# A change to a kernel

A Trainium2 kernel in Tile. Each change is traced through the code before it is run; then its result is given, and at the end why.

## The inputs

From the reference program:

~~~python
D_MODEL = 2048
BATCH = 1
SEQ = 256
DEPTH = 1
ATTN_WIDTH = D_MODEL // 2
CONV_WIDTH = D_MODEL - ATTN_WIDTH
HEAD_DIM = 128
N_HEADS = ATTN_WIDTH // HEAD_DIM
IN_COLS = 3 * ATTN_WIDTH + 2 * CONV_WIDTH
BLOCK = 256
TOP_BLOCKS = 3
Q_CHUNK = 16
CONV_K = 31
N_BUCKETS = 32
MAX_DISTANCE = 128
N_GROUPS = 4
EXPERTS_PER_GROUP = 8
N_EXPERTS = N_GROUPS * EXPERTS_PER_GROUP
EXPERT_TOP_K = 2
D_EXPERT = 256
PLE_DIM = 256
ALPHA = (2 * DEPTH) ** 0.25
BETA = (8 * DEPTH) ** -0.25
LN_EPS = 1e-5
kernel_name = "hymba_moba_conformer_hmoe_deepnorm"
_drawn_inputs = setup_inputs
def setup_inputs(seed: int = 0) -> dict:
    key = jax.random.key(seed)
    ks = jax.random.split(key, 24)
    f32 = jnp.float32
    nrm = lambda k, shape, s: jax.random.normal(k, shape, f32) * s
    return {
        "x": nrm(ks[0], (BATCH, SEQ, D_MODEL), 1.0),
        "p": nrm(ks[1], (DEPTH, BATCH, SEQ, PLE_DIM), 1.0),
        "w_in": nrm(ks[2], (DEPTH, D_MODEL, IN_COLS), D_MODEL ** -0.5),
        "conv_w": nrm(ks[3], (DEPTH, CONV_K, CONV_WIDTH), CONV_K ** -0.5),
        "conv_b": nrm(ks[4], (DEPTH, CONV_WIDTH), 0.02),
        "conv_ln_g": 1.0 + nrm(ks[5], (DEPTH, CONV_WIDTH), 0.02),
        "conv_ln_b": nrm(ks[6], (DEPTH, CONV_WIDTH), 0.02),
        "w_out": nrm(ks[7], (DEPTH, ATTN_WIDTH + CONV_WIDTH, D_MODEL), BETA * D_MODEL ** -0.5),
        "rel_bias": nrm(ks[8], (N_BUCKETS, N_HEADS), 0.5),
        "ln1_g": 1.0 + nrm(ks[9], (DEPTH, D_MODEL), 0.02),
        "ln1_b": nrm(ks[10], (DEPTH, D_MODEL), 0.02),
        "router_g_w": nrm(ks[11], (DEPTH, D_MODEL, N_GROUPS), D_MODEL ** -0.5),
        "router_g_b": nrm(ks[12], (DEPTH, N_GROUPS), 0.01),
        "router_e_w": nrm(ks[13], (DEPTH, D_MODEL, N_EXPERTS), D_MODEL ** -0.5),
        "router_e_b": nrm(ks[14], (DEPTH, N_EXPERTS), 0.01),
        "expert_w_gu": nrm(ks[15], (DEPTH, N_EXPERTS, D_MODEL, 2 * D_EXPERT), D_MODEL ** -0.5),
        "expert_w_down": nrm(ks[16], (DEPTH, N_EXPERTS, D_EXPERT, D_MODEL), BETA * D_EXPERT ** -0.5),
        "ln2_g": 1.0 + nrm(ks[17], (DEPTH, D_MODEL), 0.02),
        "ln2_b": nrm(ks[18], (DEPTH, D_MODEL), 0.02),
        "ple_w": nrm(ks[19], (DEPTH, PLE_DIM, D_MODEL), 0.5 * PLE_DIM ** -0.5),
        "ple_gate_w": nrm(ks[20], (DEPTH, D_MODEL, D_MODEL), D_MODEL ** -0.5),
    }
def setup_inputs(seed=0):
    import zlib
    import numpy as np
    out = dict(_drawn_inputs(seed))
    spreads = {}
    factors = {'conv_b': 3.532,
     'conv_ln_g': 6.003,
     'conv_ln_b': 5.896,
     'router_g_b': 6.491,
     'router_e_b': 5.383,
     'ln2_g': 2.909,
     'ln2_b': 2.928}
    for name, (base, spread) in spreads.items():
        noise = np.random.default_rng([zlib.crc32(name.encode()), seed]).standard_normal(out[name].shape)
        drawn = base * np.exp(spread * noise) if base else spread * noise
        out[name] = __import__('jax').numpy.asarray(drawn.astype(out[name].dtype))
    for name, factor in factors.items():
        out[name] = (out[name] * factor).astype(out[name].dtype)
    return out
~~~

## The kernel

This version passes the check below.

~~~python
from contextlib import ExitStack, contextmanager
import numpy as np
import concourse.bass as bass
import concourse.tile as tile
from concourse import mybir
from concourse._compat import with_exitstack
F32 = mybir.dt.float32
F32R = mybir.dt.float32r
I32 = mybir.dt.int32
AF = mybir.ActivationFunctionType
ALU = mybir.AluOpType
AX = mybir.AxisListType
SP = mybir.EngineType.SP
P = 128
T = 256
NT = 2
D = 2048
KT = D // P
NH = 8
CT = 8
CONV_K = 31
NE = 32
EPG = 8
NG = 4
CH = 512
NCH = D // CH
NB = 32
EPS = 1e-5
ALPHA = 2.0 ** 0.25
SCALE = P ** -0.5
RING = 6
STATIC = (0,)
N_DENSE = 3
BLOCKS = (((15, 32), (3, 128)), ((7, 64), (19, 32)), ((4, 128), (9, 64)),
          ((23, 32), (5, 128)), ((11, 64), (6, 128)), ((13, 64), (27, 32)))
SIDE_EVERY = 4
CONV_LATE = 600
CNORM_AT, CNORM_LATE = 4, 400
PLE_LATE = 0
WSB = 3
def _t5_bucket(n):
    n = np.maximum(n, 0)
    me = NB // 2
    nf = np.maximum(n, me).astype(np.float32)
    large = me + (np.log(nf / np.float32(me)) / np.log(128 / me) * (NB - me)).astype(np.int32)
    large = np.minimum(large, NB - 1)
    return np.where(n < me, n, large)
def _constants():
    cols, where = [], {}
    def put(name, a):
        full = np.zeros((P, a.shape[1]), np.float32)
        full[: a.shape[0]] = a
        where[name] = (sum(c.shape[1] for c in cols), a.shape[1])
        cols.append(full)
    p = np.arange(P)
    put("ident", np.eye(P))
    put("ones", np.ones((P, P)))
    put("tri", (p[:, None] < p[None, :]).astype(np.float32))
    put("st64", (p[:, None] % 64 == np.arange(64)[None]).astype(np.float32))
    put("st32", (p[:, None] % 32 == np.arange(32)[None]).astype(np.float32))
    put("iota", np.tile(np.arange(P), (P, 1)))
    put("descg", np.tile(NG - np.arange(NG), (P, 1)))
    put("desce", np.tile(NE - np.arange(NE), (P, 1)))
    e = np.arange(NE)
    st = np.isin(e, STATIC)
    kmul = np.where(st, 0, NE)
    kadd = np.where(st, -1 - e, NE - 1 - e)
    put("kmul", np.tile(kmul, (P, 1)))
    put("kadd", np.tile(kadd, (P, 1)))
    put("kmulc", kmul[:, None])
    put("kaddc", kadd[:, None])
    put("ecol", e[:, None])
    put("anti", np.eye(P)[::-1])
    put("avg", np.full((P, P), 1.0 / (CT * P)))
    i = np.arange(384)
    dist = 255 - i
    oh = np.zeros((NB + 1, 384), np.float32)
    oh[_t5_bucket(dist), i] = (dist >= 0)
    oh[NB] = dist < 0
    put("bucket", oh)
    return np.concatenate(cols, 1).astype(np.float32), where
_CONST, _CW = _constants()
_CE = _CW["anti"][0]
_SMALLS = (("convw", CT * CONV_K), ("convb", CT), ("clng", CT), ("clnb", CT), ("relb", NH),
           ("rw", KT * 36), ("rb", 36), ("g1c", KT), ("b1c", KT), ("pT", 2 * T))
_SW, _o = {}, 0
for _n, _s in _SMALLS:
    _SW[_n] = (_o, _s)
    _o += _s
_SN = _o
_SE = _SW["rw"][0]
_RN = _SW["pT"][0] - _SE
@with_exitstack
def tile_trunk(ctx, tc, xT, x, smalls, consts, win_m, win_v, wout, lnrows,
               gu, dn, plew, wgate, out):
    nc = tc.nc
    PE, ACT, DVE, POOL = nc.tensor, nc.scalar, nc.vector, nc.gpsimd
    @contextmanager
    def later(off):
        p = tc.cur_priority
        tc.cur_priority = p + off
        yield
        tc.cur_priority = p
    base = ctx.enter_context(tc.tile_pool(name="base", bufs=1))
    ringp = ctx.enter_context(tc.tile_pool(name="ring", bufs=RING))
    ps = ctx.enter_context(tc.tile_pool(name="ps", bufs=1, space=bass.MemoryType.PSUM))
    dram = ctx.enter_context(tc.tile_pool(name="dram", bufs=1, space=bass.MemoryType.DRAM))
    wsp = ctx.enter_context(tc.tile_pool(name="ws", bufs=WSB))
    rp = ctx.enter_context(tc.tile_pool(name="rp", bufs=1, side="right"))
    NC1 = _CE
    cst = base.tile([P, NC1], F32, name="cst")
    z = [base.tile([P, D], F32, name=f"z{t}") for t in range(NT)]
    epsc = base.tile([P, 1], F32, name="epsc")
    DVE.memset(epsc, EPS)
    stM, stA, stB = ExitStack(), ExitStack(), ExitStack()
    mp = stM.enter_context(tc.tile_pool(name="mp", bufs=1, side="right"))
    ap = stA.enter_context(tc.tile_pool(name="ap", bufs=1))
    cst2 = ap.tile([P, _CONST.shape[1] - NC1], F32, name="cst2")
    sml = ap.tile([P, _SE], F32, name="sml")
    def C(name):
        o, n = _CW[name]
        return cst[:, o:o + n] if o < NC1 else cst2[:, o - NC1:o - NC1 + n]
    def S_(name):
        o, n = _SW[name]
        return sml[:, o:o + n]
    def pst(shape, name, tag):
        return ps.tile(shape, F32, tag=tag, bufs={"g": 4, "d": 2, "x": 2}[tag], name=name)
    def load(src, name):
        t = ringp.tile([P, D], F32, tag="ring", name=name)
        nc.sync.dma_start(t, src)
        return t
    def split(src, h, l):
        ACT.copy(h, src)
        DVE.tensor_tensor(l, src, h.bitcast(F32), op=ALU.subtract)
    def wsplit(src, name):
        h = wsp.tile([P, CH], F32R, tag="wh", name=f"{name}h")
        l = wsp.tile([P, CH], F32R, tag="wl", name=f"{name}l")
        split(src, h, l)
        return h, l
    def mm3(o, lh, ll, rh, rl, start, stop):
        PE.matmul(o, lh, rh, start=start, stop=False)
        PE.matmul(o, lh, rl, start=False, stop=False)
        PE.matmul(o, ll, rh, start=False, stop=stop)
    def rstd_of(var, r, tmp):
        ACT.activation(r, var, AF.Sqrt, bias=epsc, scale=1.0)
        DVE.reciprocal(r, r)
        DVE.tensor_scalar(tmp, var, EPS, None, op0=ALU.add)
        DVE.tensor_tensor(tmp, tmp, r, op=ALU.mult)
        DVE.tensor_tensor(tmp, tmp, r, op=ALU.mult)
        DVE.tensor_scalar(tmp, tmp, -0.5, 1.5, op0=ALU.mult, op1=ALU.add)
        DVE.tensor_tensor(r, r, tmp, op=ALU.mult)
    xstage = [load(xT[i], f"xT{i}") for i in range(2)]
    xh = [ap.tile([P, 8, T], F32R, name=f"xh{i}") for i in range(2)]
    xl = [ap.tile([P, 8, T], F32R, name=f"xl{i}") for i in range(2)]
    for i in range(2):
        for q in range(4):
            qs = slice(2 * q, 2 * q + 2)
            split(xstage[i].rearrange("p (k t) -> p k t", k=8)[:, qs], xh[i][:, qs], xl[i][:, qs])
    def X(kt):
        return xh[kt // 8][:, kt % 8], xl[kt // 8][:, kt % 8]
    mixh = [mp.tile([P, T], F32R, name=f"mixh{i}") for i in range(KT)]
    mixl = [mp.tile([P, T], F32R, name=f"mixl{i}") for i in range(KT)]
    def projT(m, name):
        w = load(win_m[m], f"w{name}")
        o = pst([P, CH], f"p{name}", "g")[:, :T]
        for hf in range(4):
            wh, wl = wsplit(w[:, hf * CH:(hf + 1) * CH], f"ws{name}{hf}")
            for k in range(4):
                kt = hf * 4 + k
                a, b = X(kt)
                mm3(o, wh[:, k * P:(k + 1) * P], wl[:, k * P:(k + 1) * P], a, b, kt == 0, kt == KT - 1)
        return o
    ypad = CONV_K - 1
    yall = ap.tile([P, CT, T], F32, tag="yall", name="yall")
    cw = S_("convw").rearrange("p (c k) -> p c k", c=CT)
    for c in range(CT):
        pa = projT(24 + c, f"a{c}")
        if c == 0:
            nc.sync.dma_start(sml, smalls[:, :_SE])
            nc.sync.dma_start(cst, consts[:, :NC1])
            nc.sync.dma_start(cst2, consts[:, NC1:])
        pg = projT(32 + c, f"g{c}")
        u = ap.tile([P, ypad + T], F32, tag="u", bufs=CT, name=f"u{c}")
        sg = ap.tile([P, T], F32, tag="sg", bufs=2, name=f"sg{c}")
        POOL.memset(u[:, :ypad], 0.0)
        ACT.activation(sg, pg, AF.Sigmoid)
        DVE.tensor_tensor(u[:, ypad:], pa, sg, op=ALU.mult)
        y = yall[:, c]
        with later(CONV_LATE):
            DVE.tensor_scalar(y, u[:, 0:T], cw[:, c, 0:1], S_("convb")[:, c:c + 1], op0=ALU.mult, op1=ALU.add)
            for k in range(1, CONV_K):
                DVE.scalar_tensor_tensor(y, u[:, k:k + T], cw[:, c, k:k + 1], y, op0=ALU.mult, op1=ALU.add)
    v = [ap.tile([P, NH * P], F32, name=f"v{t}") for t in range(NT)]
    for c in range(2):
        o = [pst([P, CH], f"pv{c}{t}", "g") for t in range(NT)]
        for g in range(4):
            w = load(win_v[c, g], f"wv{c}{g}")
            for k in range(4):
                kt = g * 4 + k
                wh, wl = wsplit(w[:, k * CH:(k + 1) * CH], f"wsv{c}{kt}")
                a, b = X(kt)
                for t in range(NT):
                    ts_ = slice(t * P, (t + 1) * P)
                    mm3(o[t], a[:, ts_], b[:, ts_], wh, wl, kt == 0, kt == KT - 1)
        for t in range(NT):
            ACT.copy(v[t][:, c * CH:(c + 1) * CH], o[t])
    relm = ap.tile([NB + 1, NH], F32, name="relm")
    DVE.memset(relm, -1e30)
    DVE.tensor_copy(relm[:NB], S_("relb")[:NB])
    wps = pst([P, CH], "wps", "x")
    PE.matmul(wps[:NH, :384], relm, C("bucket")[:NB + 1], start=True, stop=True)
    wsb = ap.tile([NH, 384], F32, name="wsb")
    ACT.copy(wsb, wps[:NH, :384])
    wdr = dram.tile([NH, 384], F32, name="wdr")
    nc.gpsimd.dma_start(wdr, wsb)
    hank = ap.tile([P, NH, T], F32, name="hank")
    wap = wdr[:]
    nc.gpsimd.dma_start(
        hank, bass.AP(tensor=wap.tensor, offset=wap.offset, ap=[[1, P], [384, NH], [1, T]]))
    for i in range(4):
        fp = pst([P, 2, T], f"flip{i}", "x")
        PE.matmul(fp, C("anti"), hank[:, 2 * i:2 * i + 2], start=True, stop=True)
        ACT.copy(hank[:, 2 * i:2 * i + 2], fp)
    biasn = hank
    def conv_norm():
        mean = pst([P, CH], "cmean", "x")[:, :T]
        for c in range(CT):
            PE.matmul(mean, C("avg"), yall[:, c], start=c == 0, stop=c == CT - 1)
        for c in range(CT):
            DVE.tensor_tensor(yall[:, c], yall[:, c], mean, op=ALU.subtract)
        cvar = pst([P, CH], "cvar", "x")[:, :T]
        for c in range(CT):
            sq = ap.tile([P, T], F32, tag="sg", bufs=2, name=f"sq{c}")
            ACT.activation(sq, yall[:, c], AF.Square)
            PE.matmul(cvar, C("avg"), sq, start=c == 0, stop=c == CT - 1)
        crs = ap.tile([P, T], F32, name="crs")
        ctmp = ap.tile([P, T], F32, name="ctmp")
        rstd_of(cvar, crs, ctmp)
        for c in range(CT):
            DVE.tensor_tensor(yall[:, c], yall[:, c], crs, op=ALU.mult)
            cs = ap.tile([P, T], F32, tag="sg", bufs=2, name=f"cs{c}")
            ACT.activation(cs, yall[:, c], AF.Silu, bias=S_("clnb")[:, c:c + 1], scale=S_("clng")[:, c:c + 1])
            split(cs, mixh[NH + c], mixl[NH + c])
    for h in range(NH):
        if h == CNORM_AT:
            with later(CNORM_LATE):
                conv_norm()
        pq = projT(h, f"q{h}")
        pk = projT(NH + h, f"k{h}")
        qT = ap.tile([P, T], F32, tag="qT", bufs=2, name=f"qT{h}")
        kT = ap.tile([P, T], F32, tag="kT", bufs=2, name=f"kT{h}")
        ACT.copy(qT, pq)
        ACT.copy(kT, pk)
        s = pst([P, CH], f"s{h}", "x")
        PE.matmul(s[:, 0:P], qT[:, 0:P], kT[:, 0:P], start=True, stop=True)
        PE.matmul(s[:, P:P + T], qT[:, P:T], kT, start=True, stop=True)
        pr = ap.tile([P, 3 * P], F32, tag="pr", bufs=2, name=f"pr{h}")
        DVE.scalar_tensor_tensor(pr[:, 0:P], s[:, 0:P], SCALE, biasn[:, h, P:T], op0=ALU.mult, op1=ALU.add)
        DVE.scalar_tensor_tensor(pr[:, P:], s[:, P:P + T], SCALE, biasn[:, h], op0=ALU.mult, op1=ALU.add)
        nm = ap.tile([P, 2], F32, tag="nm", bufs=2, name=f"nm{h}")
        DVE.tensor_reduce(nm[:, 0:1], pr[:, 0:P], axis=AX.X, op=ALU.max, negate=True)
        DVE.tensor_reduce(nm[:, 1:2], pr[:, P:], axis=AX.X, op=ALU.max, negate=True)
        sm = ap.tile([P, 2], F32, tag="sm", bufs=2, name=f"sm{h}")
        ACT.activation(pr[:, 0:P], pr[:, 0:P], AF.Exp, bias=nm[:, 0:1], accum_out=sm[:, 0:1])
        ACT.activation(pr[:, P:], pr[:, P:], AF.Exp, bias=nm[:, 1:2], accum_out=sm[:, 1:2])
        DVE.reciprocal(sm, sm)
        DVE.tensor_scalar(pr[:, 0:P], pr[:, 0:P], sm[:, 0:1], None, op0=ALU.mult)
        DVE.tensor_scalar(pr[:, P:], pr[:, P:], sm[:, 1:2], None, op0=ALU.mult)
        tp = pst([P, CH], f"tp{h}", "x")
        for i in range(3):
            PE.transpose(tp[:, i * P:(i + 1) * P], pr[:, i * P:(i + 1) * P], C("ident"))
        pt = ap.tile([P, 3 * P], F32, tag="pt", bufs=2, name=f"pt{h}")
        ACT.copy(pt, tp[:, :3 * P])
        av = pst([P, CH], f"av{h}", "d")[:, :T]
        hs = slice(h * P, (h + 1) * P)
        PE.matmul(av, v[0][:, hs], pt[:, 0:T], start=True, stop=False)
        PE.matmul(av[:, P:], v[1][:, hs], pt[:, T:], start=False, stop=True)
        split(av, mixh[h], mixl[h])
    stA.close()
    bp = stB.enter_context(tc.tile_pool(name="bp", bufs=1))
    rw = bp.tile([P, _RN], F32, name="rw")
    nc.sync.dma_start(rw, smalls[:, _SE:_SE + _RN])
    def R_(name):
        o, n = _SW[name]
        return rw[:, o - _SE:o - _SE + n]
    for t in range(NT):
        nc.sync.dma_start(z[t], x[t * P:(t + 1) * P])
    lng = bp.tile([P, D], F32, name="lng")
    lnb = bp.tile([P, D], F32, name="lnb")
    nc.sync.dma_start(lng, lnrows[0:1].to_broadcast([P, D]))
    nc.sync.dma_start(lnb, lnrows[1:2].to_broadcast([P, D]))
    st1 = [bp.tile([P, NCH, 6], F32, name=f"st1{t}") for t in range(NT)]
    rw3 = R_("rw").rearrange("p (k n) -> p k n", k=KT)
    gW = bp.tile([P, KT, 36], F32, name="gW")
    bW = bp.tile([P, KT, 36], F32, name="bW")
    DVE.tensor_tensor(gW, rw3, R_("g1c").unsqueeze(2).to_broadcast([P, KT, 36]), op=ALU.mult)
    DVE.tensor_tensor(bW, rw3, R_("b1c").unsqueeze(2).to_broadcast([P, KT, 36]), op=ALU.mult)
    gbs = bp.tile([P, 2, 36], F32, name="gbs")
    DVE.tensor_reduce(gbs[:, 0], gW.rearrange("p k n -> p n k"), axis=AX.X, op=ALU.add)
    DVE.tensor_reduce(gbs[:, 1], bW.rearrange("p k n -> p n k"), axis=AX.X, op=ALU.add)
    gbp = pst([P, 2, 36], "gbp", "x")
    PE.matmul(gbp[:, 0], C("ones"), gbs[:, 0], start=True, stop=True)
    PE.matmul(gbp[:, 1], C("ones"), gbs[:, 1], start=True, stop=False)
    PE.matmul(gbp[:, 1], C("ones")[0:1], R_("rb")[0:1], start=False, stop=True)
    gb = bp.tile([P, 2, 36], F32, name="gb")
    ACT.copy(gb, gbp)
    def stats(zt, st, c):
        DVE.bn_stats(st[:, c], zt[:, c * CH:(c + 1) * CH])
    lgp = pst([P, CH], "lgp", "g")[:, :T]
    for c in range(NCH):
        o = [pst([P, CH], f"po{c}{t}", "g") for t in range(NT)]
        for gi, g in enumerate((2, 3, 0, 1)):
            w = load(wout[c, g], f"wo{c}{g}")
            for k in range(4):
                kt = g * 4 + k
                wh, wl = wsplit(w[:, k * CH:(k + 1) * CH], f"wso{c}{kt}")
                for t in range(NT):
                    ts_ = slice(t * P, (t + 1) * P)
                    mm3(o[t], mixh[kt][:, ts_], mixl[kt][:, ts_], wh, wl,
                        gi == 0 and k == 0, gi == 3 and k == 3)
        zT = bp.tile([P, 4, T], F32, tag="zT", bufs=2, name=f"zT{c}")
        for t in range(NT):
            cs = slice(c * CH, (c + 1) * CH)
            DVE.scalar_tensor_tensor(z[t][:, cs], z[t][:, cs], ALPHA, o[t], op0=ALU.mult, op1=ALU.add)
            stats(z[t], st1[t], c)
            tp = pst([P, 4, P], f"zp{t}{c}", "x")
            for k in range(4):
                kt = c * 4 + k
                PE.transpose(tp[:, k], z[t][:, kt * P:(kt + 1) * P], C("ident"))
            ACT.copy(zT[:, :, t * P:(t + 1) * P], tp)
        for k in range(4):
            kt = c * 4 + k
            PE.matmul(lgp[:36], gW[:, kt], zT[:, k], start=kt == 0, stop=kt == KT - 1)
    stM.close()
    hp = ctx.enter_context(tc.tile_pool(name="hp", bufs=1, side="right"))
    def norm_stats(st, pool, name):
        mv = pool.tile([P, 2], F32, name=f"mv{name}")
        DVE.bn_aggr(mv, st)
        r = pool.tile([P, 1], F32, name=f"r{name}")
        tmp = pool.tile([P, 1], F32, name=f"rt{name}")
        rstd_of(mv[:, 1:2], r, tmp)
        return mv, r
    def norm_transpose(zt, t, c, mv, r, g, b, Th, Tl, name):
        cs = slice(c * CH, (c + 1) * CH)
        DVE.scalar_tensor_tensor(zt[:, cs], zt[:, cs], mv[:, 0:1], g[:, cs], op0=ALU.subtract, op1=ALU.mult)
        DVE.scalar_tensor_tensor(zt[:, cs], zt[:, cs], r, b[:, cs], op0=ALU.mult, op1=ALU.add)
        tp = pst([P, 4, P], f"tr{name}{t}{c}", "x")
        for k in range(4):
            kt = c * 4 + k
            PE.transpose(tp[:, k], zt[:, kt * P:(kt + 1) * P], C("ident"))
        split(tp, Th[:, c * 4:c * 4 + 4, t * P:(t + 1) * P], Tl[:, c * 4:c * 4 + 4, t * P:(t + 1) * P])
    mvr = [norm_stats(st1[t], bp, f"n1{t}") for t in range(NT)]
    lgT = bp.tile([36, T], F32, name="lgT")
    ACT.copy(lgT, lgp[:36])
    lps = pst([P, NT, 36], "lps", "x")
    for t in range(NT):
        PE.transpose(lps[:, t], lgT[:, t * P:(t + 1) * P], C("ident")[:36, :36])
    lg = bp.tile([P, NT, 36], F32, name="lg")
    nmu = bp.tile([P, NT], F32, name="nmu")
    for t in range(NT):
        mv, r = mvr[t]
        DVE.tensor_scalar(nmu[:, t:t + 1], mv[:, 0:1], -1.0, None, op0=ALU.mult)
        DVE.scalar_tensor_tensor(lg[:, t], gb[:, 0], nmu[:, t:t + 1], lps[:, t], op0=ALU.mult, op1=ALU.add)
        DVE.scalar_tensor_tensor(lg[:, t], lg[:, t], r, gb[:, 1], op0=ALU.mult, op1=ALU.add)
    G_ = lg[:, :, 0:NG]
    E_ = lg[:, :, NG:]
    def rt(name, n, pool=None):
        return (pool or bp).tile([P, NT, n], F32, name=name)
    def bc(a, n):
        return a.to_broadcast([P, NT, n])
    def cb(name, n):
        return C(name).unsqueeze(1).to_broadcast([P, NT, n])
    def first_max(src, desc, n, name):
        m = rt(f"{name}m", 1)
        DVE.tensor_reduce(m, src, axis=AX.X, op=ALU.max)
        q = rt(f"{name}q", n)
        DVE.tensor_tensor(q, src, bc(m, n), op=ALU.is_equal)
        DVE.tensor_tensor(q, q, cb(desc, n), op=ALU.mult)
        mq = rt(f"{name}mq", 1)
        DVE.tensor_reduce(mq, q, axis=AX.X, op=ALU.max)
        oh = rt(f"{name}oh", n)
        DVE.tensor_tensor(oh, q, bc(mq, n), op=ALU.is_equal)
        return m, oh
    gm, goh = first_max(G_, "descg", NG, "g")
    gd = rt("gd", NG)
    DVE.tensor_tensor(gd, G_, bc(gm, NG), op=ALU.subtract)
    ACT.activation(gd, gd, AF.Exp)
    pg_ = rt("pg_", 1)
    DVE.tensor_reduce(pg_, gd, axis=AX.X, op=ALU.add)
    gmask = rt("gmask", NG)
    DVE.tensor_scalar(gmask, goh, -1.0, 1e30, op0=ALU.add, op1=ALU.mult)
    el = rt("el", NE)
    for t in range(NT):
        DVE.tensor_tensor(el[:, t].rearrange("p (g e) -> p g e", g=NG),
                          E_[:, t].rearrange("p (g e) -> p g e", g=NG),
                          gmask[:, t].unsqueeze(2).to_broadcast([P, NG, EPG]), op=ALU.add)
    m1, oh1 = first_max(el, "desce", NE, "e")
    el2 = rt("el2", NE)
    DVE.tensor_scalar(el2, oh1, -2e30, None, op0=ALU.mult)
    DVE.tensor_tensor(el2, el2, el, op=ALU.add)
    m2, oh2 = first_max(el2, "desce", NE, "f")
    rr = rt("rr", 1)
    DVE.tensor_tensor(rr, m2, m1, op=ALU.subtract)
    ACT.activation(rr, rr, AF.Exp)
    den = rt("den", 1)
    DVE.tensor_scalar(den, rr, 1.0, None, op0=ALU.add)
    DVE.tensor_tensor(den, den, pg_, op=ALU.mult)
    c1 = rt("c1", 1)
    DVE.reciprocal(c1, den)
    c2 = rt("c2", 1)
    DVE.tensor_tensor(c2, c1, rr, op=ALU.mult)
    Aas = rt("Aas", NE)
    DVE.tensor_tensor(Aas, oh1, oh2, op=ALU.add)
    comb = rt("comb", NE, rp)
    cmb2 = rt("cmb2", NE)
    DVE.tensor_tensor(comb, oh1, bc(c1, NE), op=ALU.mult)
    DVE.tensor_tensor(cmb2, oh2, bc(c2, NE), op=ALU.mult)
    DVE.tensor_tensor(comb, comb, cmb2, op=ALU.add)
    cnt = pst([P, CH], "cnt", "x")
    PE.matmul(cnt[:, 0:NE], C("ones"), Aas[:, 0], start=True, stop=False)
    PE.matmul(cnt[:, 0:NE], C("ones"), Aas[:, 1], start=False, stop=True)
    PE.matmul(cnt[:NE, 64:65], Aas[:, 0], C("ones")[:, 0:1], start=True, stop=False)
    PE.matmul(cnt[:NE, 64:65], Aas[:, 1], C("ones")[:, 0:1], start=False, stop=True)
    pos = pst([P, NT, NE], "pos", "x")
    PE.matmul(pos[:, 0], C("tri"), Aas[:, 0], start=True, stop=True)
    PE.matmul(pos[:, 1], C("ones"), Aas[:, 0], start=True, stop=False)
    PE.matmul(pos[:, 1], C("tri"), Aas[:, 1], start=False, stop=True)
    krow = bp.tile([NE, NE], F32, name="krow")
    DVE.tensor_tensor(krow, cnt[:NE, 0:NE], C("kmul")[:NE], op=ALU.mult)
    DVE.tensor_tensor(krow, krow, C("kadd")[:NE], op=ALU.add)
    kcol = bp.tile([NE, 1], F32, name="kcol")
    DVE.tensor_scalar(kcol, cnt[:NE, 64:65], C("kmulc")[:NE], C("kaddc")[:NE], op0=ALU.mult, op1=ALU.add)
    kgt = bp.tile([NE, NE], F32, name="kgt")
    DVE.tensor_scalar(kgt, krow, kcol, None, op0=ALU.is_gt)
    rank = bp.tile([NE, 1], F32, name="rank")
    DVE.tensor_reduce(rank, kgt, axis=AX.X, op=ALU.add)
    perm = bp.tile([NE, NE], F32, name="perm")
    DVE.tensor_scalar(perm, C("iota")[:NE, :NE], rank, None, op0=ALU.is_equal)
    ordp = pst([P, CH], "ordp", "x")
    PE.matmul(ordp[0:1, 0:NE], C("ecol")[:NE], perm, start=True, stop=True)
    order = rp.tile([1, NE], I32, name="order")
    DVE.tensor_copy(order, ordp[0:1, 0:NE])
    pm = rt("pm", NE)
    DVE.tensor_scalar(pm, pos, 1.0, None, op0=ALU.add)
    DVE.tensor_tensor(pm, pm, Aas, op=ALU.mult)
    DVE.tensor_scalar(pm, pm, -1.0, None, op0=ALU.add)
    tps = pst([P, CH], "tps", "x")
    for t in range(NT):
        PE.transpose(tps[:NE, t * P:(t + 1) * P], pm[:, t], C("ident"))
        PE.transpose(tps[:NE, T + t * P:T + (t + 1) * P], comb[:, t], C("ident"))
    tsb = bp.tile([NE, 2 * T], F32, name="tsb")
    ACT.copy(tsb, tps[:NE])
    srt = pst([P, 2, NT, NE], "srt", "x")
    for i in range(2):
        for t in range(NT):
            PE.matmul(srt[:, i, t], tsb[:, i * T + t * P:i * T + (t + 1) * P], perm, start=True, stop=True)
    sc = rp.tile([P, 2, NT, NE], F32, name="sc")
    DVE.tensor_copy(sc, srt)
    poss = sc[:, 0]
    combs = sc[:, 1]
    hTh = hp.tile([P, KT, T], F32R, name="hTh")
    hTl = hp.tile([P, KT, T], F32R, name="hTl")
    hh = [hp.tile([P, D], F32R, name=f"hh{t}") for t in range(NT)]
    hl = [hp.tile([P, D], F32R, name=f"hl{t}") for t in range(NT)]
    for c in range(NCH):
        for t in range(NT):
            norm_transpose(z[t], t, c, *mvr[t], lng, lnb, hTh, hTl, "h")
    pT = bp.tile([P, 2, T], F32, name="pT")
    o_ = _SW["pT"][0]
    pdr = dram.tile([NT, P, D], F32, name="pdr")
    with later(PLE_LATE):
        pw = [load(plew[k], f"pw{k}") for k in range(2)]
        nc.sync.dma_start(pT, smalls[:, o_:o_ + 2 * T].rearrange("p (k t) -> p k t", k=2))
        for t in range(NT):
            for c in range(NCH):
                cs = slice(c * CH, (c + 1) * CH)
                pl = pst([P, CH], f"pl{c}{t}", "d")
                for k in range(2):
                    PE.matmul(pl, pT[:, k, t * P:(t + 1) * P], pw[k][:, cs], start=k == 0, stop=k == 1)
                ple = bp.tile([P, CH], F32, tag="ple", bufs=3, name=f"ple{t}{c}")
                ACT.copy(ple, pl)
                nc.gpsimd.dma_start(pdr[t, :, cs], ple)
    def sources(src):
        kind, i = src
        if kind == "static":
            gs = [gu[i, g] for g in range(4)]
            ds_ = [dn[i, k] for k in range(2)]
        else:
            e = nc.values_load(order[0:1, i:i + 1], engines=[SP], min_val=0, max_val=NE - 1,
                               skip_runtime_bounds_check_because="an expert's index from a permutation")
            gs = [gu[bass.ds(e, 1), g].rearrange("o p f -> (o p) f") for g in range(4)]
            ds_ = [dn[bass.ds(e, 1), k].rearrange("o p f -> (o p) f") for k in range(2)]
        return f"{kind[0]}{i}", gs, ds_
    def activate(nat, w, name):
        at = rp.tile([P, T], F32, tag="at", bufs=2, name=f"at{name}")
        ACT.activation(at, nat[:, :T], AF.Silu)
        DVE.scalar_tensor_tensor(at, at, w, nat[:, T:], op0=ALU.mult, op1=ALU.mult)
        return at
    def dense(src, cw_):
        name, gs, ds_ = sources(src)
        F = [pst([P, CH], f"F{name}_{t}", "g") for t in range(NT)]
        for g in range(4):
            gp = load(gs[g], f"gu{name}{g}")
            for k in range(4):
                kt = g * 4 + k
                wh, wl = wsplit(gp[:, k * CH:(k + 1) * CH], f"wsg{name}{kt}")
                for t in range(NT):
                    ts_ = slice(t * P, (t + 1) * P)
                    mm3(F[t], hTh[:, kt, ts_], hTl[:, kt, ts_], wh, wl, kt == 0, kt == KT - 1)
            yield
        ah = rp.tile([P, 2, T], F32R, tag="dah", name=f"dah{name}")
        al = rp.tile([P, 2, T], F32R, tag="dal", name=f"dal{name}")
        for t in range(NT):
            at = activate(F[t], cw_(t), f"{name}{t}")
            tp = pst([P, 2, P], f"dtp{name}{t}", "x")
            for k in range(2):
                PE.transpose(tp[:, k], at[:, k * P:(k + 1) * P], C("ident"))
            split(tp, ah[:, :, t * P:(t + 1) * P], al[:, :, t * P:(t + 1) * P])
        dp = [load(ds_[k], f"dn{name}{k}") for k in range(2)]
        for n in range(NCH):
            cs = slice(n * CH, (n + 1) * CH)
            o = [pst([P, CH], f"do{name}{n}{t}", "d") for t in range(NT)]
            for k in range(2):
                wh, wl = wsplit(dp[k][:, cs], f"wsd{name}{n}{k}")
                for t in range(NT):
                    ts_ = slice(t * P, (t + 1) * P)
                    mm3(o[t], ah[:, k, ts_], al[:, k, ts_], wh, wl, k == 0, k == 1)
            for t in range(NT):
                DVE.tensor_tensor(z[t][:, cs], z[t][:, cs], o[t], op=ALU.add)
            if n == 1:
                yield
        yield
    for e in STATIC:
        for _ in dense(("static", e), lambda t, e=e: comb[:, t, e:e + 1]):
            pass
    for t in range(NT):
        split(z[t], hh[t], hl[t])
        ACT.mul(z[t], z[t], ALPHA)
    stB.close()
    stC = ExitStack()
    cp = stC.enter_context(tc.tile_pool(name="cp", bufs=1))
    def gather(blocks, name):
        S = cp.tile([P, NT, 2, 224], F32R, tag="S", bufs=1, name=f"S{name}")
        info = []
        for b, (r0, M) in enumerate(blocks):
            G = P // M
            W = (2 * G - 1) * M
            io = C("iota")[:, :M].unsqueeze(1).to_broadcast([P, G, M])
            Sw = cp.tile([P, NT, P], F32, tag="Sw", name=f"Sw{name}{b}")
            for t in range(NT):
                DVE.tensor_tensor(
                    S[:, t, b, :P].rearrange("p (g m) -> p g m", g=G), io,
                    poss[:, t, r0:r0 + G].unsqueeze(2).to_broadcast([P, G, M]), op=ALU.is_equal)
                if G > 1:
                    DVE.tensor_copy(S[:, t, b, P:W], S[:, t, b, :W - P].bitcast(F32))
                DVE.tensor_tensor(
                    Sw[:, t].rearrange("p (g m) -> p g m", g=G),
                    S[:, t, b, :P].bitcast(F32).rearrange("p (g m) -> p g m", g=G),
                    combs[:, t, r0:r0 + G].unsqueeze(2).to_broadcast([P, G, M]), op=ALU.mult)
            wp = pst([P, 2], f"wp{name}{b}", "x")
            for t in range(NT):
                PE.matmul(wp[:, 0:1], Sw[:, t], C("ones")[:, 0:1], start=t == 0, stop=t == 1)
            w = cp.tile([P, 1], F32, tag="w", bufs=4, name=f"w{name}{b}")
            ACT.copy(w, wp[:, 0:1])
            tabs = []
            for n in range(G):
                tp = pst([P, CH], f"stp{name}{b}{n}", "x")[:, :T]
                o = ((G - n) % G) * M
                for t in range(NT):
                    PE.transpose(tp[:, t * P:(t + 1) * P], S[:, t, b, o:o + P].bitcast(F32), C("ident"))
                sct = cp.tile([P, T], F32R, tag="sct", bufs=7, name=f"sct{name}{b}{n}")
                ACT.copy(sct, tp)
                tabs.append(sct)
            info.append((r0, M, w, tabs, f"{name}{b}"))
        XT = []
        for q in range(8):
            xp = pst([P, 2, T], f"xp{name}{q}", "x")
            for k in range(2):
                kt = q * 2 + k
                i = 0
                for t in range(NT):
                    for hx in (hh, hl):
                        PE.matmul(xp[:, k].rearrange("p (b s) -> p b s", b=2),
                                  hx[t][:, kt * P:(kt + 1) * P], S[:, t, :, :P],
                                  start=i == 0, stop=i == 3)
                        i += 1
            xs = cp.tile([P, 2, T], F32, tag="XT", bufs=10, name=f"XT{name}{q}")
            if q % 2:
                ACT.copy(xs, xp)
            else:
                DVE.tensor_copy(xs, xp)
            XT.append(xs)
        return info, XT
    def block(info, XT, b, before_down=None, done=None):
        r0, M, w, tabs, name = info
        G = P // M
        st = {128: None, 64: "st64", 32: "st32"}[M]
        srcs = [sources(("rank", r0 + e)) for e in range(G)]
        folds = []
        for e in range(G):
            _, gs, _ = srcs[e]
            s0 = b * P + e * M
            pg = pst([P, CH], f"pg{name}{e}", "g")
            for g in range(4):
                gp = load(gs[g], f"gu{name}{e}{g}")
                for k in range(4):
                    kt = g * 4 + k
                    j = kt % G
                    PE.matmul(pg[j * M:(j + 1) * M], XT[kt // 2][:, kt % 2, s0:s0 + M],
                              gp[:, k * CH:(k + 1) * CH],
                              start=kt < G, stop=kt >= KT - G, tile_position=(0, j * M) if G > 1 else None)
                yield
            if G > 1:
                pgs = cp.tile([P, CH], F32, tag="pgs", bufs=4, name=f"pgs{name}{e}")
                ACT.copy(pgs, pg)
                folds.append(pgs)
        if G > 1:
            nat = pst([P, CH], f"nat{name}", "g")
            for e in range(G):
                PE.matmul(nat[e * M:(e + 1) * M], C(st), folds[e], start=True, stop=True,
                          tile_position=(0, e * M))
        else:
            nat = pg
        at = activate(nat, w, name)
        tp = pst([P, 2, P], f"atp{name}", "x")
        for k in range(2):
            PE.transpose(tp[:, k], at[:, k * P:(k + 1) * P], C("ident"))
        aT = cp.tile([P, 2, P], F32, tag="aT", bufs=2, name=f"aT{name}")
        DVE.tensor_copy(aT, tp)
        if before_down:
            before_down()
        Yh = [cp.tile([P, CH], F32R, tag="Yh", bufs=4, name=f"Yh{name}{n}") for n in range(NCH)]
        Yl = [cp.tile([P, CH], F32R, tag="Yl", bufs=4, name=f"Yl{name}{n}") for n in range(NCH)]
        for e in range(G):
            _, _, ds_ = srcs[e]
            dp = [load(ds_[k], f"dn{name}{e}{k}") for k in range(2)]
            for q in range(4 // G):
                dps = pst([P, CH], f"dp{name}{e}{q}", "d")
                for k in range(2):
                    for n in range(q * G, (q + 1) * G):
                        j = (n + e) % G
                        PE.matmul(dps[j * M:(j + 1) * M], aT[:, k, e * M:(e + 1) * M],
                                  dp[k][:, n * CH:(n + 1) * CH],
                                  start=k == 0, stop=k == 1, tile_position=(0, j * M) if G > 1 else None)
                for n in range(q * G, (q + 1) * G):
                    j = (n + e) % G
                    js = slice(j * M, (j + 1) * M)
                    split(dps[js], Yh[n][js], Yl[n][js])
            yield
            yield
        for n in range(NCH):
            for t in range(NT):
                o = pst([P, CH], f"so{name}{n}{t}", "x")
                ts_ = slice(t * P, (t + 1) * P)
                sct = tabs[n % G]
                PE.matmul(o, sct[:, ts_], Yh[n], start=True, stop=False)
                PE.matmul(o, sct[:, ts_], Yl[n], start=False, stop=True)
                zs = z[t][:, n * CH:(n + 1) * CH]
                DVE.tensor_tensor(zs, zs, o, op=ALU.add)
                if done:
                    done(t, n)
    def main_stream():
        nxt = [gather(BLOCKS[0], "p0")]
        for i in range(len(BLOCKS)):
            info, XT = nxt[0]
            def ahead(i=i):
                if i + 1 < len(BLOCKS):
                    nxt[0] = gather(BLOCKS[i + 1], f"p{i + 1}")
            for b in range(2):
                for _ in block(info[b], XT, b, ahead if b else None,
                               done if b and i == len(BLOCKS) - 1 else None):
                    yield BLOCKS[i][b][1]
    def side_stream():
        for r in range(N_DENSE):
            yield from dense(("rank", r), lambda t, r=r: combs[:, t, r:r + 1])
    st2 = [rp.tile([P, NCH, 6], F32, name=f"st2{t}") for t in range(NT)]
    def done(t, c):
        stats(z[t], st2[t], c)
    side = side_stream()
    n = 0
    for M in main_stream():
        if M == 32:
            n += 1
            if n % SIDE_EVERY == SIDE_EVERY - 1:
                next(side, None)
    assert next(side, None) is None
    stC.close()
    dp_ = ctx.enter_context(tc.tile_pool(name="dp", bufs=1))
    g2 = dp_.tile([P, D], F32, name="g2")
    b2 = dp_.tile([P, D], F32, name="b2")
    nc.sync.dma_start(g2, lnrows[2:3].to_broadcast([P, D]))
    nc.sync.dma_start(b2, lnrows[3:4].to_broadcast([P, D]))
    h2h, h2l = hTh, hTl
    mvr = [norm_stats(st2[t], dp_, f"n2{t}") for t in range(NT)]
    for c in range(NCH):
        for t in range(NT):
            norm_transpose(z[t], t, c, *mvr[t], g2, b2, h2h, h2l, "H")
    ple = [dp_.tile([P, D], F32, name=f"plr{t}") for t in range(NT)]
    for c in range(NCH):
        cs = slice(c * CH, (c + 1) * CH)
        o = [pst([P, CH], f"pe{c}{t}", "g") for t in range(NT)]
        for g in range(4):
            w = load(wgate[c, g], f"wg{c}{g}")
            if c == 0 and g == 3:
                for t in range(NT):
                    nc.sync.dma_start(ple[t], pdr[t])
            for k in range(4):
                kt = g * 4 + k
                wh, wl = wsplit(w[:, k * CH:(k + 1) * CH], f"wse{c}{kt}")
                for t in range(NT):
                    ts_ = slice(t * P, (t + 1) * P)
                    mm3(o[t], h2h[:, kt, ts_], h2l[:, kt, ts_], wh, wl, kt == 0, kt == KT - 1)
        for t in range(NT):
            sg = dp_.tile([P, CH], F32, tag="osg", bufs=4, name=f"osg{c}{t}")
            ACT.activation(sg, o[t], AF.Sigmoid)
            DVE.tensor_tensor(sg, sg, ple[t][:, cs], op=ALU.mult)
            DVE.tensor_tensor(sg, sg, z[t][:, cs], op=ALU.add)
            nc.sync.dma_start(out[t * P:(t + 1) * P, cs], sg)
def _layout(i):
    f = lambda a: np.ascontiguousarray(np.asarray(a))
    a = {k: np.asarray(v) for k, v in i.items()}
    xx = a["x"][0]
    w = a["w_in"][0]
    d = {}
    d["xT"] = f(xx.T.reshape(2, 8, P, T).transpose(0, 2, 1, 3).reshape(2, P, D))
    d["x"] = f(xx)
    sm = np.zeros((P, _SN), np.float32)
    def put(name, v):
        o, n = _SW[name]
        sm[:v.shape[0], o:o + n] = v.reshape(v.shape[0], n)
    put("convw", a["conv_w"][0].T.reshape(CT, P, CONV_K).transpose(1, 0, 2))
    put("convb", a["conv_b"][0].reshape(CT, P).T)
    put("clng", a["conv_ln_g"][0].reshape(CT, P).T)
    put("clnb", a["conv_ln_b"][0].reshape(CT, P).T)
    rw = np.concatenate([a["router_g_w"][0], a["router_e_w"][0]], 1)
    put("rw", rw.reshape(KT, P, 36).transpose(1, 0, 2))
    put("rb", np.concatenate([a["router_g_b"][0], a["router_e_b"][0]])[None])
    put("g1c", a["ln1_g"][0].reshape(KT, P).T)
    put("b1c", a["ln1_b"][0].reshape(KT, P).T)
    put("relb", a["rel_bias"])
    put("pT", a["p"][0, 0].T.reshape(2, P, T).transpose(1, 0, 2))
    d["smalls"] = sm
    d["consts"] = _CONST
    d["win_m"] = f(w.reshape(KT, P, 40, P).transpose(2, 1, 0, 3).reshape(40, P, D))
    def chunks(m, nc_):
        return f(m.reshape(4, 4, P, nc_, CH).transpose(3, 0, 2, 1, 4).reshape(nc_, 4, P, D))
    d["win_v"] = chunks(w[:, 2048:3072], 2)
    d["wout"] = chunks(a["w_out"][0], NCH)
    d["lnrows"] = f(np.stack([a["ln1_g"][0], a["ln1_b"][0], a["ln2_g"][0], a["ln2_b"][0]]))
    d["gu"] = f(a["expert_w_gu"][0].reshape(NE, 4, 4, P, CH).transpose(0, 1, 3, 2, 4).reshape(NE, 4, P, D))
    d["dn"] = f(a["expert_w_down"][0].reshape(NE, 2, P, D))
    d["plew"] = f(a["ple_w"][0].reshape(2, P, D))
    d["wgate"] = chunks(a["ple_gate_w"][0], NCH)
    return d
def kernel(**inputs):
    import concourse.bacc as _bacc
    import concourse.tile as _tile
    from concourse.bass_utils import run_bass_kernel_spmd as _run
    nc = _bacc.Bacc("TRN2", target_bir_lowering=False, num_devices=1)
    arrays, args = {}, []
    for name, a in _layout(inputs).items():
        arrays[f"in_{name}_dram"] = a
        args.append(nc.dram_tensor(f"in_{name}_dram", a.shape, mybir.dt.from_np(a.dtype), kind="ExternalInput").ap())
    o = nc.dram_tensor("out_0_dram", (T, D), F32, kind="ExternalOutput").ap()
    with _tile.TileContext(nc) as tc:
        tile_trunk(tc, *args, o)
    r = _run(nc, [arrays], core_ids=[0])
    return r.results[0]["out_0_dram"].reshape(1, T, D)
~~~

## The check

Each version is built for the chip and then run in the instruction-level simulator with its race detector on. The run must end, and the outputs must be finite and agree with the reference within bounds. A version can fail by a data race, a semaphore race, a deadlock, NaN or inf, wrong values, a read of memory that it has not written, or a refusal by the build. The simulator fills memory that was never written with NaN and refuses most reads of bytes that still belong to an earlier tile. Tile gives a tile its slot at its first write; tiles of one tag take their slots in the order in which the code first writes them, while other ready work may be reordered; a deadlock over slots is found when the kernel is built. The race detector takes semaphore waits and drains, with what follows from them, as order. Queue order serves between TensorE's matmuls and transposes, except in the row-tile case below; on another engine it does not order a compute instruction's write after an earlier compute instruction's read, whatever the distance. It also counts as data races, when nothing orders them, two engines on one PSUM bank and 32-partition quadrant, reads included; two matmuls from different row tiles of one tiling mode into one bank and quadrant; and two Pool instructions in which different Q7 cores both read or both write the same 16 partitions, the cores being counted from each operand's start partition. A wait on an engine's compute instruction covers its earlier compute instructions. Most reads of SBUF or PSUM bytes last written under another tensor's name are refused, padding included.

## Change 1, to the kernel above

~~~diff
--- before.py
+++ after.py
@@ -31,9 +31,8 @@
 RING = 6
 STATIC = (0,)
 N_DENSE = 3
-BLOCKS = (((15, 32), (3, 128)), ((7, 64), (19, 32)), ((4, 128), (9, 64)),
-          ((23, 32), (5, 128)), ((11, 64), (6, 128)), ((13, 64), (27, 32)))
-SIDE_EVERY = 4
+PAIRS = (((15, 32), (3, 128), 0), ((7, 64), (8 + 1, 64), None), ((19, 32), (4, 128), 1),
+         ((11, 64), (13, 64), None), ((23, 32), (5, 128), 2), ((27, 32), (6, 128), None))
 CONV_LATE = 600
 CNORM_AT, CNORM_LATE = 4, 400
 PLE_LATE = 0
@@ -350,9 +349,20 @@
             PE.transpose(tp[:, k], zt[:, kt * P:(kt + 1) * P], C("ident"))
         split(tp, Th[:, c * 4:c * 4 + 4, t * P:(t + 1) * P], Tl[:, c * 4:c * 4 + 4, t * P:(t + 1) * P])
     mvr = [norm_stats(st1[t], bp, f"n1{t}") for t in range(NT)]
+    hTh = hp.tile([P, KT, T], F32R, name="hTh")
+    hTl = hp.tile([P, KT, T], F32R, name="hTl")
+    hh = [hp.tile([P, D], F32R, name=f"hh{t}") for t in range(NT)]
+    hl = [hp.tile([P, D], F32R, name=f"hl{t}") for t in range(NT)]
+    def first_norm(c):
+        for t in range(NT):
+            norm_transpose(z[t], t, c, *mvr[t], lng, lnb, hTh, hTl, "h")
+    def behind(ins):
+        return tc.issue_after(ins.ins)
+    first_norm(0)
+    first_norm(1)
     lgT = bp.tile([36, T], F32, name="lgT")
     ACT.copy(lgT, lgp[:36])
-    lps = pst([P, NT, 36], "lps", "x")
+    lps = pst([P, NT, 36], "lps", "d")
     for t in range(NT):
         PE.transpose(lps[:, t], lgT[:, t * P:(t + 1) * P], C("ident")[:36, :36])
     lg = bp.tile([P, NT, 36], F32, name="lg")
@@ -410,18 +420,18 @@
     c2 = rt("c2", 1)
     DVE.tensor_tensor(c2, c1, rr, op=ALU.mult)
     Aas = rt("Aas", NE)
-    DVE.tensor_tensor(Aas, oh1, oh2, op=ALU.add)
+    aas = DVE.tensor_tensor(Aas, oh1, oh2, op=ALU.add)
     comb = rt("comb", NE, rp)
     cmb2 = rt("cmb2", NE)
     DVE.tensor_tensor(comb, oh1, bc(c1, NE), op=ALU.mult)
     DVE.tensor_tensor(cmb2, oh2, bc(c2, NE), op=ALU.mult)
     DVE.tensor_tensor(comb, comb, cmb2, op=ALU.add)
-    cnt = pst([P, CH], "cnt", "x")
+    cnt = pst([P, CH], "cnt", "d")
     PE.matmul(cnt[:, 0:NE], C("ones"), Aas[:, 0], start=True, stop=False)
     PE.matmul(cnt[:, 0:NE], C("ones"), Aas[:, 1], start=False, stop=True)
     PE.matmul(cnt[:NE, 64:65], Aas[:, 0], C("ones")[:, 0:1], start=True, stop=False)
     PE.matmul(cnt[:NE, 64:65], Aas[:, 1], C("ones")[:, 0:1], start=False, stop=True)
-    pos = pst([P, NT, NE], "pos", "x")
+    pos = pst([P, NT, NE], "pos", "d")
     PE.matmul(pos[:, 0], C("tri"), Aas[:, 0], start=True, stop=True)
     PE.matmul(pos[:, 1], C("ones"), Aas[:, 0], start=True, stop=False)
     PE.matmul(pos[:, 1], C("tri"), Aas[:, 1], start=False, stop=True)
@@ -436,21 +446,21 @@
     DVE.tensor_reduce(rank, kgt, axis=AX.X, op=ALU.add)
     perm = bp.tile([NE, NE], F32, name="perm")
     DVE.tensor_scalar(perm, C("iota")[:NE, :NE], rank, None, op0=ALU.is_equal)
-    ordp = pst([P, CH], "ordp", "x")
+    ordp = pst([P, CH], "ordp", "d")
     PE.matmul(ordp[0:1, 0:NE], C("ecol")[:NE], perm, start=True, stop=True)
     order = rp.tile([1, NE], I32, name="order")
-    DVE.tensor_copy(order, ordp[0:1, 0:NE])
+    odi = DVE.tensor_copy(order, ordp[0:1, 0:NE])
     pm = rt("pm", NE)
     DVE.tensor_scalar(pm, pos, 1.0, None, op0=ALU.add)
     DVE.tensor_tensor(pm, pm, Aas, op=ALU.mult)
     DVE.tensor_scalar(pm, pm, -1.0, None, op0=ALU.add)
-    tps = pst([P, CH], "tps", "x")
+    tps = pst([P, CH], "tps", "d")
     for t in range(NT):
         PE.transpose(tps[:NE, t * P:(t + 1) * P], pm[:, t], C("ident"))
         PE.transpose(tps[:NE, T + t * P:T + (t + 1) * P], comb[:, t], C("ident"))
     tsb = bp.tile([NE, 2 * T], F32, name="tsb")
     ACT.copy(tsb, tps[:NE])
-    srt = pst([P, 2, NT, NE], "srt", "x")
+    srt = pst([P, 2, NT, NE], "srt", "d")
     for i in range(2):
         for t in range(NT):
             PE.matmul(srt[:, i, t], tsb[:, i * T + t * P:i * T + (t + 1) * P], perm, start=True, stop=True)
@@ -458,13 +468,10 @@
     DVE.tensor_copy(sc, srt)
     poss = sc[:, 0]
     combs = sc[:, 1]
-    hTh = hp.tile([P, KT, T], F32R, name="hTh")
-    hTl = hp.tile([P, KT, T], F32R, name="hTl")
-    hh = [hp.tile([P, D], F32R, name=f"hh{t}") for t in range(NT)]
-    hl = [hp.tile([P, D], F32R, name=f"hl{t}") for t in range(NT)]
-    for c in range(NCH):
-        for t in range(NT):
-            norm_transpose(z[t], t, c, *mvr[t], lng, lnb, hTh, hTl, "h")
+    with behind(aas):
+        first_norm(2)
+    with behind(odi):
+        first_norm(3)
     pT = bp.tile([P, 2, T], F32, name="pT")
     o_ = _SW["pT"][0]
     pdr = dram.tile([NT, P, D], F32, name="pdr")
@@ -474,7 +481,7 @@
         for t in range(NT):
             for c in range(NCH):
                 cs = slice(c * CH, (c + 1) * CH)
-                pl = pst([P, CH], f"pl{c}{t}", "d")
+                pl = pst([P, CH], f"pl{c}{t}", "g")
                 for k in range(2):
                     PE.matmul(pl, pT[:, k, t * P:(t + 1) * P], pw[k][:, cs], start=k == 0, stop=k == 1)
                 ple = bp.tile([P, CH], F32, tag="ple", bufs=3, name=f"ple{t}{c}")
@@ -530,12 +537,18 @@
             if n == 1:
                 yield
         yield
-    for e in STATIC:
-        for _ in dense(("static", e), lambda t, e=e: comb[:, t, e:e + 1]):
+    st_gen = [dense(("static", e), lambda t, e=e: comb[:, t, e:e + 1]) for e in STATIC]
+    for g in st_gen:
+        for _ in range(4):
+            next(g)
+    for c in range(NCH):
+        cs = slice(c * CH, (c + 1) * CH)
+        for t in range(NT):
+            split(z[t][:, cs], hh[t][:, cs], hl[t][:, cs])
+            ACT.mul(z[t][:, cs], z[t][:, cs], ALPHA)
+    for g in st_gen:
+        for _ in g:
             pass
-    for t in range(NT):
-        split(z[t], hh[t], hl[t])
-        ACT.mul(z[t], z[t], ALPHA)
     stB.close()
     stC = ExitStack()
     cp = stC.enter_context(tc.tile_pool(name="cp", bufs=1))
@@ -562,16 +575,7 @@
                 PE.matmul(wp[:, 0:1], Sw[:, t], C("ones")[:, 0:1], start=t == 0, stop=t == 1)
             w = cp.tile([P, 1], F32, tag="w", bufs=4, name=f"w{name}{b}")
             ACT.copy(w, wp[:, 0:1])
-            tabs = []
-            for n in range(G):
-                tp = pst([P, CH], f"stp{name}{b}{n}", "x")[:, :T]
-                o = ((G - n) % G) * M
-                for t in range(NT):
-                    PE.transpose(tp[:, t * P:(t + 1) * P], S[:, t, b, o:o + P].bitcast(F32), C("ident"))
-                sct = cp.tile([P, T], F32R, tag="sct", bufs=7, name=f"sct{name}{b}{n}")
-                ACT.copy(sct, tp)
-                tabs.append(sct)
-            info.append((r0, M, w, tabs, f"{name}{b}"))
+            info.append((r0, M, w, S, f"{name}{b}"))
         XT = []
         for q in range(8):
             xp = pst([P, 2, T], f"xp{name}{q}", "x")
@@ -592,7 +596,7 @@
             XT.append(xs)
         return info, XT
     def block(info, XT, b, before_down=None, done=None):
-        r0, M, w, tabs, name = info
+        r0, M, w, S, name = info
         G = P // M
         st = {128: None, 64: "st64", 32: "st32"}[M]
         srcs = [sources(("rank", r0 + e)) for e in range(G)]
@@ -627,6 +631,15 @@
             PE.transpose(tp[:, k], at[:, k * P:(k + 1) * P], C("ident"))
         aT = cp.tile([P, 2, P], F32, tag="aT", bufs=2, name=f"aT{name}")
         DVE.tensor_copy(aT, tp)
+        tabs = []
+        for n in range(G):
+            tp = pst([P, CH], f"stp{name}{n}", "x")[:, :T]
+            o = ((G - n) % G) * M
+            for t in range(NT):
+                PE.transpose(tp[:, t * P:(t + 1) * P], S[:, t, b, o:o + P].bitcast(F32), C("ident"))
+            sct = cp.tile([P, T], F32R, tag="sct", bufs=6, name=f"sct{name}{n}")
+            ACT.copy(sct, tp)
+            tabs.append(sct)
         if before_down:
             before_down()
         Yh = [cp.tile([P, CH], F32R, tag="Yh", bufs=4, name=f"Yh{name}{n}") for n in range(NCH)]
@@ -659,31 +672,38 @@
                 DVE.tensor_tensor(zs, zs, o, op=ALU.add)
                 if done:
                     done(t, n)
-    def main_stream():
-        nxt = [gather(BLOCKS[0], "p0")]
-        for i in range(len(BLOCKS)):
-            info, XT = nxt[0]
-            def ahead(i=i):
-                if i + 1 < len(BLOCKS):
-                    nxt[0] = gather(BLOCKS[i + 1], f"p{i + 1}")
-            for b in range(2):
-                for _ in block(info[b], XT, b, ahead if b else None,
-                               done if b and i == len(BLOCKS) - 1 else None):
-                    yield BLOCKS[i][b][1]
-    def side_stream():
-        for r in range(N_DENSE):
-            yield from dense(("rank", r), lambda t, r=r: combs[:, t, r:r + 1])
     st2 = [rp.tile([P, NCH, 6], F32, name=f"st2{t}") for t in range(NT)]
     def done(t, c):
         stats(z[t], st2[t], c)
-    side = side_stream()
-    n = 0
-    for M in main_stream():
-        if M == 32:
-            n += 1
-            if n % SIDE_EVERY == SIDE_EVERY - 1:
-                next(side, None)
-    assert next(side, None) is None
+    def dense_rank(r):
+        return dense(("rank", r), lambda t: combs[:, t, r:r + 1])
+    nxt = [gather(PAIRS[0][:2], "p0")]
+    for i, (b0, b1, side) in enumerate(PAIRS):
+        info, XT = nxt[0]
+        def ahead():
+            if i + 1 < len(PAIRS):
+                nxt[0] = gather(PAIRS[i + 1][:2], f"p{i + 1}")
+        last = done if i == len(PAIRS) - 1 else None
+        s0 = block(info[0], XT, 0, ahead if b0[1] == 32 else None, last if b0[1] == 32 else None)
+        s1 = block(info[1], XT, 1, None if b0[1] == 32 else ahead, None if b0[1] == 32 else last)
+        sd = dense_rank(side) if side is not None else iter(())
+        if b0[1] == 32:
+            for n in range(16):
+                next(s0)
+                for _ in range((n + 1) * 6 // 16 - n * 6 // 16):
+                    next(s1)
+            for _ in s1:
+                pass
+            for n, _ in enumerate(s0):
+                if n % 4 != 3:
+                    next(sd, None)
+        else:
+            for _ in s0:
+                pass
+            for _ in s1:
+                pass
+        for _ in sd:
+            pass
     stC.close()
     dp_ = ctx.enter_context(tc.tile_pool(name="dp", bufs=1))
     g2 = dp_.tile([P, D], F32, name="g2")
~~~

### Trace

1. Hunks in order.
   - `BLOCKS` and `SIDE_EVERY` become `PAIRS`, holding a side rank or None.
   - `hTh, hTl, hh, hl` are created earlier. `first_norm(c)` runs for c=0,1 before the router and for c=2,3 under `tc.issue_after`.
   - `lps, cnt, pos, ordp, tps, srt` move from PSUM tag "x" (2 slots) to "d" (2).
   - `pl` moves from "d" to "g" (4).
   - The static expert is split around the `hh/hl` split and the ALPHA scaling, now by chunks of 512.
   - The `sct` tables move from `gather` into `block`, 7 slots to 6; `info` carries `S` (1 slot).
   - The main loop drives two blocks and one dense side.

2. Coverage of ranks. Dense: 0, 1, 2. M=128: 3, 4, 5, 6. M=64: 7-8, 9-10, 11-12, 13-14. M=32: 15-18, 19-22, 23-26, 27-30. The static expert has key `-1-e` = -1, so it takes rank 31. All 32 appear once, with the same M per rank as before; `8 + 1` is 9.

3. First norms. Does `first_norm(0)` overwrite a z chunk still needed? The router logits come from `zT`, transposed from z before `stM.close()`. The statistics `st1` are finished and `mvr` precedes the call. `lng` and `lnb` were loaded under the same names. Tile tracks the in-place write after the `zp` transposes. `hTh` lands in space that `mp` gave up; its release waits for the last `mixh` matmul. Those bytes are then written under the new names before any read.

4. Can `issue_after` close a cycle? `aas` depends on `lg`, `lps` and the maxima; `odi` on `cnt`, `perm` and `ordp`. None depends on `first_norm(2)` or `first_norm(3)`. The edges run from later-traced Vector instructions to an earlier one on the same engine. Tag "x" between chunks 1 and 2 holds no router tile now, so the `tr` tiles recycle among themselves. Acyclic.

5. Tag "d" by hand, two slots. `lps` takes one and is released after both `lg` operations. `cnt` and `pos` then fill both. `ordp` needs `cnt` gone: `krow` and `kcol` read it, and `perm` comes later still. `tps` needs `pos` gone: `pm` is its reader, and `tps` reads `pm`. `srt` follows once `ordp` or `tps` is read by `odi` or `tsb`. Every wait points back.
   Accumulation: `cnt` columns 0:32 finish before column 64's `start=True` clears bits in the bank, which by the Trainium skill's PSUM page clears bits and not data. `pos` has the same shape of sequence.
   `pl` in "g": after `lgp` is copied, four slots cycle eight `pl` tiles, each read by `ACT.copy`; then F takes two.

6. Static expert. `dense` yields 4 times in the gu loop, once at n==1 and once at the end. Four `next` calls stop after the last F matmul, with nothing added to z. Then chunk by chunk `hh`, `hl` take the normalised z and z becomes ALPHA·z; the resumed generator adds the expert's output. So z = ALPHA·h + e0, and the gathered operand is h alone. Earlier the expert's output was added first, so it was also scaled by ALPHA and entered `hh`. Does the new order harm values? DeepNorm takes ALPHA times the residual plus the branch, so it moves towards the formula. F holds two "g" banks meanwhile, and no other "g" tile comes until `activate` reads it.

7. Yield counts. An M=32 block: 4·4 = 16 before its fold, then 2 per expert = 8. An M=128 block: 4 + 2 = 6. The increment `(n+1)*6//16 - n*6//16` fires at n=2, 5, 7, 10, 13, 15: six `next(s1)`, all available, so no StopIteration. `for _ in s1` then runs its scatter. `enumerate(s0)` meets 8 yields and advances `sd` at 6 of them, matching dense's 6; the last loop finishes it.

8. Is `S`, with one slot, overwritten by the next gather while a table is needed? In 32-first pairs, s0 stops at its 16th yield, s1 runs to the end with its tables, then s0 builds four tables, and only after that `before_down()` calls `ahead`. In 64/64 pairs s0 finishes first, and s1 builds tables before `ahead`. So every transpose reading the old `S` precedes the new `S` in code; the new first write waits only on earlier work.
   Table bounds: G=4, n=1 gives o=96, read 96:224, with W=224. G=2, n=1 gives 64:192 with W=192. G=1 reads 0:128 with W=128. All written bytes.

9. Other tags under interleaving.
   - `XT`, 10 slots: eight old ones are read only by gate/up matmuls, all emitted before `ahead`.
   - `w`: four slots, two per gather, and both old ones are consumed by `activate`.
   - `sct`: at most 4 from s0 plus one from s1 awaiting release, within 6.
   - `Yh/Yl`: s1's four are emitted at n=13 and scattered before s0 creates its four.
   - `pgs`: only s0 makes them in a mixed pair, four.
   - "g": s1 holds one bank, s0's tiles turn over the other three; after s1 reads its tile, `nat` finds room.
   - Ring: side `dp` holds two across the n==1 yield while s0's two come and go; six suffice.
   - "x" and "d": each tile is consumed before a yield, so none is held across an interleave.
   - Index registers: s0's 4 plus s1's 1, then 4 plus the side's 1; an old M=32 block beside a dense one also needed 5.

10. PSUM partners. Groups of different interleaved blocks, or of a block and its side, sit in different tiles, hence banks, so no `first_mm` of one clears the other's bits. Column positions (0, j·M) are as before, with no row tiles. `split` reads one bank from ScalarE and VectorE; the language gives Tile's bank tracking as serialising that pair.

11. The last pair. `last` goes to s0 (rank 27, M=32), which finishes after s1, with no side. Its `done(t, n)` follows each final z add, so `st2` sees complete chunks. `ahead` reads `i` within its own trip and does nothing at i=5.

12. Space: `cp` loses one `sct` slot of 1 KiB; `hp` tiles are the same size and already coexisted with `bp`. No growth.

13. Weighing: no step left a fault. The riskiest access is the late transpose of the single-slot `S`, closed by the tables being built before `before_down()` and by s1 being drained first. Residual doubt lies in the builder's treatment of `issue_after(ins.ins)`. The forecast is a pass.

Verdict before the run: it passes the check (chance of passing: 84 in 100).

### Result

The version passed the check.

## Why change 1 passed

A near version deadlocked:

~~~text
DeadlockException: Deadlock detected!
Tile sctp503_7512 (needed by I-7513, InstTensorCopy from kernel.py::585) is waiting for a slot of tag 'sct' of pool 'cp' (bufs=7); all of that tag's slots are held by sctp400_7044, sctp401_7049, sctp402_7054, sctp403_7059, sctp500_7497, sctp501_7502, sctp502_7507.
Tile xpp50_7529 (needed by I-7530, InstMatmult from kernel.py::596) is waiting for a slot of tag 'x' of pool 'ps' (bufs=2); all of that tag's slots are held by stpp503_7509, stpp510_7524.
[cut]
~~~

From that version to this one:

~~~diff
--- before.py
+++ after.py
@@ -576,14 +576,5 @@
             w = cp.tile([P, 1], F32, tag="w", bufs=4, name=f"w{name}{b}")
             ACT.copy(w, wp[:, 0:1])
-            tabs = []
-            for n in range(G):
-                tp = pst([P, CH], f"stp{name}{b}{n}", "x")[:, :T]
-                o = ((G - n) % G) * M
-                for t in range(NT):
-                    PE.transpose(tp[:, t * P:(t + 1) * P], S[:, t, b, o:o + P].bitcast(F32), C("ident"))
-                sct = cp.tile([P, T], F32R, tag="sct", bufs=7, name=f"sct{name}{b}{n}")
-                ACT.copy(sct, tp)
-                tabs.append(sct)
-            info.append((r0, M, w, tabs, f"{name}{b}"))
+            info.append((r0, M, w, S, f"{name}{b}"))
         XT = []
         for q in range(8):
@@ -606,5 +597,5 @@
         return info, XT
     def block(info, XT, b, before_down=None, done=None):
-        r0, M, w, tabs, name = info
+        r0, M, w, S, name = info
         G = P // M
         st = {128: None, 64: "st64", 32: "st32"}[M]
@@ -641,4 +632,13 @@
         aT = cp.tile([P, 2, P], F32, tag="aT", bufs=2, name=f"aT{name}")
         DVE.tensor_copy(aT, tp)
+        tabs = []
+        for n in range(G):
+            tp = pst([P, CH], f"stp{name}{n}", "x")[:, :T]
+            o = ((G - n) % G) * M
+            for t in range(NT):
+                PE.transpose(tp[:, t * P:(t + 1) * P], S[:, t, b, o:o + P].bitcast(F32), C("ident"))
+            sct = cp.tile([P, T], F32R, tag="sct", bufs=6, name=f"sct{name}{n}")
+            ACT.copy(sct, tp)
+            tabs.append(sct)
         if before_down:
             before_down()
~~~

Tile's message on the near version shows the weak place: tag `sct` with 7 slots. There `gather` built the tables. In a mixed pair the 32-row block runs its `before_down` last, so when pair 4 gathers pair 5, `sctp400` to `sctp403` are still needed by its scatter. Pair 5, `(27, 32), (6, 128)`, needs 4 + 1 more: 9 against 7.

The message lists exactly those four plus `sctp500` to `sctp502`. `stpp503` and `stpp510` then hold both "x" banks waiting for table slots, and `xpp50` finds none. Likely (the tail is cut) the scatter that would free `sctp400` to `sctp403` needs "x" for its `so` tiles, which come later in that tag's order; that closes the circle. A next pair of two 64-row blocks makes 4 + 4 = 8, leaving one "x" bank moving, which fits the printed lines, whose waiting tiles are all of pair 5.

The passing version builds tables in `block`, just before `if before_down:`, and `info.append((r0, M, w, S, f"{name}{b}"))` carries `S` instead. A gather now takes no `sct` slot. At most 4 + 1 are live within 6. The single-slot `S` holds because all transposes of the old one are written before `before_down()`.

In the kernel before the change, `ahead` ran only in the second block, so at most 1 + 6 = 7 tables were live.

The trace in hindsight. Step 8 decided it: every table is built from the old `S` before `ahead` writes the new one. Step 9 added the count that matters, four tables plus one within six slots. The trace did not ask what tables built in `gather` would have cost, which is the near version's fault. The pass settles the doubt over `tc.issue_after(ins.ins)` for the build and the simulator. On a chip this is not run.

To carry over. When two blocks are interleaved and the next gather is issued from the one that finishes last, count per tag the tiles still awaiting their last reader plus those the gather writes, and see whether waiting tiles hold the banks the reader needs.
